# A change to a kernel

A Trainium2 kernel in Tile. Each change is traced through the code before it is run; then its result is given, and at the end why.

## The inputs

From the reference program:

~~~python
D_MODEL = 2048
BATCH = 1
SEQ = 128
DEPTH = 1
DEC_BATCH = 1
DEC_SEQ = 512
PAST_LEN = 128
GRID_W = 64
N_HEADS = 8
QK_NOPE_DIM = 128
ROPE_DIM = 64
V_DIM = 128
KV_RANK = 256
ATTN_W = N_HEADS * V_DIM
CONV_W = D_MODEL - ATTN_W
CONV_K = 3
Q_COLS = N_HEADS * (QK_NOPE_DIM + ROPE_DIM)
IN_COLS = Q_COLS + KV_RANK + ROPE_DIM + 3 * CONV_W
D_FF = -(-8 * D_MODEL // (3 * 256)) * 256
Q_BLOCK = 128
ROPE_THETA = 10000.0
EPS = 1e-6
kernel_name = "hybrid_mla_shortconv_diffusion_step"
_drawn_inputs = setup_inputs
def setup_inputs(seed: int = 0) -> dict:
    key = jax.random.key(seed)
    ks = jax.random.split(key, 24)
    f32 = jnp.float32
    def nrm(k, shape, s=1.0):
        return jax.random.normal(k, shape, f32) * s
    def gain(k, shape):
        return 1.0 + 0.05 * jax.random.normal(k, shape, f32)
    return {
        'x_prompt': nrm(ks[0], (BATCH, SEQ, D_MODEL)),
        'x_sample': nrm(ks[1], (DEC_BATCH, DEC_SEQ, D_MODEL)),
        'cache_ckv': nrm(ks[2], (DEC_BATCH, DEPTH, PAST_LEN, KV_RANK)),
        'cache_krope': nrm(ks[3], (DEC_BATCH, DEPTH, PAST_LEN, ROPE_DIM)),
        'c': nrm(ks[4], (DEC_BATCH, D_MODEL)),
        'c_ctx': nrm(ks[5], (D_MODEL,)),
        'w_ada': nrm(ks[6], (DEPTH, D_MODEL, 6 * D_MODEL), 0.5 * D_MODEL ** -0.5),
        'b_ada': nrm(ks[7], (DEPTH, 6 * D_MODEL), 0.02),
        'g_norm1': gain(ks[8], (DEPTH, D_MODEL)),
        'w_in': nrm(ks[9], (DEPTH, D_MODEL, IN_COLS), D_MODEL ** -0.5),
        'g_kv': gain(ks[10], (DEPTH, KV_RANK)),
        'w_uk': nrm(ks[11], (DEPTH, KV_RANK, N_HEADS, QK_NOPE_DIM), KV_RANK ** -0.5),
        'w_uv': nrm(ks[12], (DEPTH, KV_RANK, N_HEADS, V_DIM), KV_RANK ** -0.5),
        'w_conv': nrm(ks[13], (DEPTH, CONV_K, CONV_W), CONV_K ** -0.5),
        'g_attn_out': gain(ks[14], (DEPTH, ATTN_W)),
        'g_conv_out': gain(ks[15], (DEPTH, CONV_W)),
        'w_out': nrm(ks[16], (DEPTH, D_MODEL, D_MODEL), D_MODEL ** -0.5),
        'g_norm2': gain(ks[17], (DEPTH, D_MODEL)),
        'w_gate_up': nrm(ks[18], (DEPTH, D_MODEL, 2 * D_FF), D_MODEL ** -0.5),
        'w_down': nrm(ks[19], (DEPTH, D_FF, D_MODEL), D_FF ** -0.5),
        'g_final': gain(ks[20], (D_MODEL,)),
    }
def setup_inputs(seed=0):
    import zlib
    import numpy as np
    out = dict(_drawn_inputs(seed))
    spreads = {}
    factors = {'cache_krope': 3.351, 'g_attn_out': 5.654, 'g_conv_out': 5.62, 'g_norm2': 4.099}
    for name, (base, spread) in spreads.items():
        noise = np.random.default_rng([zlib.crc32(name.encode()), seed]).standard_normal(out[name].shape)
        drawn = base * np.exp(spread * noise) if base else spread * noise
        out[name] = __import__('jax').numpy.asarray(drawn.astype(out[name].dtype))
    for name, factor in factors.items():
        out[name] = (out[name] * factor).astype(out[name].dtype)
    return out
~~~

## The kernel

This version passes the check below. Lines that stand in the diff are not repeated here, as marked.

~~~python
from contextlib import ExitStack
import numpy as np
import concourse.bacc as bacc
import concourse.bass as bass
import concourse.tile as tile
from concourse import mybir
from concourse.bass_utils import run_bass_kernel_spmd
F32 = mybir.dt.float32
F32R = mybir.dt.float32r
AF = mybir.ActivationFunctionType
ALU = mybir.AluOpType
AX = mybir.AxisListType
P = 128
D = 2048
KT = D // P
NH = 8
NOPE = 128
ROPE = 64
KVR = 256
CW = 1024
DFF = 5632
NMID = DFF // P
CHUNK = 4
NCH = NMID // CHUNK
S = 512
C = 128
QK = NOPE + ROPE
# ... lines 28 to 40 stand in the diff
def build(nc, a):
    with tile.TileContext(nc) as tc, ExitStack() as es:
        pool = es.enter_context(tc.tile_pool(name="sb", bufs=1))
# ... lines 44 to 56 stand in the diff
        return psum.tile([P, 512], F32, name="psB", tag="psB", bufs=2)
    def sam(t):
# ... lines 59 to 81 stand in the diff
        if len(dims) == 2:
            ap = ap.rearrange("p (a b) -> p a b", a=dims[0])
        return ap
# ... lines 85 to 109 stand in the diff
        V.tensor_tensor(tt, oo, oo, op=ALU.mult)
# ... lines 111 to 160 stand in the diff
            T.transpose(pb[:, 256 + v * P:256 + (v + 1) * P], ev[:, v * P:(v + 1) * P], ident)
        col = pb[:, 256:512].rearrange("p (v j x) -> p j v x", v=2, j=4)[:, :, :, 0]
# ... lines 163 to 218 stand in the diff
        for q in range(4):
            i, o_ = 32 * q, 32 * (q ^ 1)
            V.tensor_tensor(t[o_:o_ + 32], sam(p)[i:i + 32], sin[i:i + 32], op=ALU.mult)
        V.tensor_tensor(sam(o), sam(o), t, op=ALU.add)
        A.copy(pro(o), pro(p))
        return o
    ckv_h, ckv_l = [R(F32R, (P, 640)) for _ in range(2)], [R(F32R, (P, 640)) for _ in range(2)]
    ckvp = pool.tile([P, 2, C], F32, name="ckvp")
    ssq = R()
    add_sq(ssq, part[0], True)
    add_sq(ssq, part[1], False)
    rk = rstd(ssq, KVR)
    ctx = cst("ctx", 2, P)
    for i in range(2):
        n = R()
        V.scalar_tensor_tensor(n, part[i], cst("gkv")[:, i:i + 1], rk, op0=ALU.mult, op1=ALU.mult)
        split(ckv_h[i][:, 0:128], ckv_l[i][:, 0:128], ctx[:, i, :])
        split(two(ckv_h[i][:, 128:640], 256), two(ckv_l[i][:, 128:640], 256), sam(n))
        A.copy(two(ckvp[:, i, :], 64), pro(n))
    nc.scalar.dma_start(a["o_ckv"], ckvp)
    kr_h, kr_l = R(F32R, (P, 640)), R(F32R, (P, 640))
    ko = rope(part[2])
    split(kr_h[:, 0:128], kr_l[:, 0:128], cst("ctxkr"))
# ... lines 242 to 309 stand in the diff
            pb = psB()
            pv = pb.rearrange("p (t e d) -> p t e d", t=2, e=2)
            for t in range(t0, t0 + n):
# ... lines 313 to 321 stand in the diff
        for r in range(2):
            T.matmul(pb[:, 0:256], ckvp[:, r, :], raw[:, 1, r, :], start=r == 0, stop=r == 1)
        vp = small([P, 256], "vp")
# ... lines 325 to 487 stand in the diff
    col = np.tile(np.arange(GRID_W, dtype=np.float32), rows)
    nf = ROPE // 4
    inv = np.float32(10000.0) ** (-np.arange(nf, dtype=np.float32) / np.float32(nf))
    ang = np.concatenate([row[:, None] * inv, col[:, None] * inv], axis=-1).astype(np.float32)
    cos, sin = np.cos(ang).T, np.sin(ang).T
    return np.ascontiguousarray(np.stack([np.concatenate([cos] * 4), np.concatenate([sin, -sin] * 2)])
                                .reshape(2, P, 2, 256).astype(np.float32))
def _arrays(i):
    i = {k: np.asarray(v) for k, v in i.items()}
    d = {}
    xs, xp = i["x_sample"][0], i["x_prompt"][0]
    x = np.concatenate([xs[:256], xp[:64], xs[256:], xp[64:]])
    d["x"] = np.ascontiguousarray(x.T.reshape(KT, P, 2, 320))
    dup = lambda v: np.repeat(_feat(v)[:, :, None], 2, axis=2).reshape(P, -1)
# ... lines 502 to 530 stand in the diff
    d["w_out"] = _cols(np.concatenate([wo[CW:], wo[:CW]]), KT)
    gu = i["w_gate_up"][0].reshape(D, 2, NMID, P).transpose(0, 2, 1, 3).reshape(D, -1)
    d["w_gu"] = _cols(gu, 2 * NMID)
# ... lines 534 to 540 stand in the diff
    aps = {n: nc.dram_tensor(n, v.shape, F32, kind="ExternalInput").ap() for n, v in arrays.items()}
    for n, s in _OUTS.items():
# ... lines 543 to 549 stand in the diff
    kr = np.ascontiguousarray(res["o_kr"].T)[None, None]
    return yp, ys, ckv, kr
~~~

## The check

Each version is built for the chip and then run in the instruction-level simulator with its race detector on. The run must end, and the outputs must be finite and agree with the reference within bounds. A version can fail by a data race, a semaphore race, a deadlock, NaN or inf, wrong values, a read of memory that it has not written, or a refusal by the build. The simulator fills memory that was never written with NaN and refuses most reads of bytes that still belong to an earlier tile. Tile gives a tile its slot at its first write; tiles of one tag take their slots in the order in which the code first writes them, while other ready work may be reordered; a deadlock over slots is found when the kernel is built. The race detector takes semaphore waits and drains, with what follows from them, as order. Queue order serves between TensorE's matmuls and transposes, except in the row-tile case below; on another engine it does not order a compute instruction's write after an earlier compute instruction's read, whatever the distance. It also counts as data races, when nothing orders them, two engines on one PSUM bank and 32-partition quadrant, reads included; two matmuls from different row tiles of one tiling mode into one bank and quadrant; and two Pool instructions in which different Q7 cores both read or both write the same 16 partitions, the cores being counted from each operand's start partition. A wait on an engine's compute instruction covers its earlier compute instructions. Most reads of SBUF or PSUM bytes last written under another tensor's name are refused, padding included.

## Change 1, to the kernel above

~~~diff
--- before.py
+++ after.py
@@ -28,13 +28,18 @@
 SCALE = QK ** -0.5
 EPS = 1e-6
 GRID_W = 64
-NR = 61
-NEARLY = 8
+NR = 63
+NFILL = 6
+NW = 4
+ADA_LOW = 400
+FILL_LOW = 600
+NEARLY = 10
+GROUPS = [[0]] + [[k, k + 1] for k in range(1, 15, 2)] + [[15]]
 _OFF = {}
 _n = 0
-for _name, _w in (("cc", 2 * KT), ("bada", 2 * 96), ("g1", 2 * KT), ("g2", 2 * KT), ("gkv", 2),
+for _name, _w in (("bada", 2 * 96), ("g1", 2 * KT), ("g2", 2 * KT), ("gkv", 2),
                   ("gattn", 8), ("gconv", 8), ("gfin", KT), ("wconv", 24), ("ident", P),
-                  ("ctx", 2 * P), ("ctxkr", P)):
+                  ("ctx", 2 * P), ("ctxkr", P), ("sel", 4)):
     _OFF[_name] = (_n, _n + _w)
     _n += _w
 NCONST = _n
@@ -44,13 +49,17 @@
         psum = es.enter_context(tc.tile_pool(name="ps", bufs=1, space=bass.MemoryType.PSUM))
         _emit(nc, tc, pool, psum, a)
 def _emit(nc, tc, pool, psum, a):
-    V, A, T = nc.vector, nc.scalar, nc.tensor
+    V, A, T, G = nc.vector, nc.scalar, nc.tensor, nc.gpsimd
     def R(dtype=F32, shape=(P, 2, 320), name="r"):
         return pool.tile(list(shape), dtype, name=name, tag="R", bufs=NR)
     def Wt(kind, shape, dtype):
-        return pool.tile(list(shape), dtype, name=kind, tag=kind, bufs=3)
+        return pool.tile(list(shape), dtype, name=kind, tag=kind, bufs=3 if kind == "wr" else NW)
     def small(shape, name, bufs=2, dtype=F32):
         return pool.tile(list(shape), dtype, name=name, tag=name, bufs=bufs)
+    def aw():
+        return pool.tile([P, 512], F32, name="aw", tag="aw", bufs=5)
+    def xin():
+        return pool.tile([P, 2, 320], F32, name="xin", tag="xin", bufs=3)
     def psA():
         return psum.tile([P, 2, 512], F32, name="psA", tag="psA", bufs=3)
     def psB():
@@ -59,23 +68,33 @@
         return t[:, :, 0:256]
     def pro(t):
         return t[:, :, 256:320]
+    def row(t):
+        return t[:, :, 0:320]
     def two(ap, n):
         return ap.rearrange("p (j n) -> p j n", j=2)
+    PARTS = ((0, sam), (1, pro))
     def split(hi, lo, src):
         A.copy(hi, src)
         V.tensor_tensor(lo, src, hi.bitcast(F32), op=ALU.subtract)
-    def load_split(src, shape):
+    def split_mul(hi, lo, src, s):
+        A.mul(hi, src, s)
+        V.scalar_tensor_tensor(lo, src, s, hi.bitcast(F32), op0=ALU.mult, op1=ALU.subtract)
+    def load(src, shape):
         raw = Wt("wr", shape, F32)
         nc.sync.dma_start(raw, src)
+        return raw
+    def wsplit(raw):
+        shape = raw.shape
         hi, lo = Wt("wh", shape, F32R), Wt("wl", shape, F32R)
         split(hi, lo, raw)
         return hi, lo
-    def mm3(out, wh, wl, xh, xl, first, last):
-        for i, (w, x) in enumerate(((wh, xh), (wh, xl), (wl, xh))):
-            for j in range(2):
-                T.matmul(out[:, j, 0:320], w, x[:, j, :], start=first and i == 0, stop=last and i == 2)
+    def mm3(out, w, x, first, last, n=320, halves=(0, 1)):
+        for i, (p, q) in enumerate(((0, 0), (0, 1), (1, 0))):
+            for j in halves:
+                T.matmul(out[:, j, 0:n], w[p], x[q][:, j, 0:n], start=first and i == 0, stop=last and i == 2)
+    cc = pool.tile([P, KT, 2], F32, name="cc")
+    nc.sync.dma_start(cc, a["cc"])
     const = pool.tile([P, NCONST], F32, name="const")
-    nc.sync.dma_start(const, a["const"])
     def cst(name, *dims):
         lo, hi = _OFF[name]
         ap = const[:, lo:hi]
@@ -85,25 +104,24 @@
     ident = cst("ident")
     bada = cst("bada", 96, 2)
     ones = pool.tile([P, P], F32, name="ones")
-    nc.gpsimd.memset(ones, 1.0)
+    G.memset(ones, 1.0)
     eps = pool.tile([P, 1], F32, name="eps")
-    nc.gpsimd.memset(eps, EPS)
+    G.memset(eps, EPS)
     sc = pool.tile([P, KT, 2], F32, name="sc")
-    A.activation(sc, cst("cc", KT, 2), AF.Silu)
     scp = R(F32, (P, KT, 32))
-    nc.gpsimd.memset(scp, 0.0)
+    G.memset(scp, 0.0)
+    A.activation(sc, cc, AF.Silu)
     A.copy(scp[:, :, 0:2], sc)
-    mod1 = pool.tile([P, 2, KT, 2], F32, name="mod1")
+    mod1 = pool.tile([P, KT, 2, 2], F32, name="mod1")
     mod2 = pool.tile([P, 64, 2], F32, name="mod2")
-    def rstd(ssq, width, out=None, sl=slice(0, 320)):
+    def rstd(ssq, width, halves=(0, 1), out=None):
         out = out or R()
-        n = sl.stop - sl.start
+        hs = slice(halves[0], halves[-1] + 1)
         ps = psA()
-        pv = ps[:, :, 0:n]
-        for j in range(2):
-            T.matmul(ps[:, j, 0:n], ones, ssq[:, j, sl], start=True, stop=True)
+        for j in halves:
+            T.matmul(ps[:, j, 0:320], ones, ssq[:, j, :], start=True, stop=True)
         v, t = R(), R()
-        vv, tt, oo = v[:, :, 0:n], t[:, :, 0:n], out[:, :, sl]
+        pv, vv, tt, oo = ps[:, hs, 0:320], v[:, hs, :], t[:, hs, :], out[:, hs, :]
         A.activation(tt, pv, AF.Ln, bias=eps, scale=1.0 / width)
         V.tensor_scalar(vv, pv, 1.0 / width, EPS, op0=ALU.mult, op1=ALU.add)
         A.activation(oo, tt, AF.Exp, scale=-0.5)
@@ -111,50 +129,47 @@
         V.scalar_tensor_tensor(tt, tt, -0.5, vv, op0=ALU.mult, op1=ALU.mult)
         V.scalar_tensor_tensor(oo, tt, 1.5, oo, op0=ALU.add, op1=ALU.mult)
         return out
-    def add_sq(acc, t, first):
+    def add_sq(acc, t, first, e=G):
         if first:
             A.activation(acc, t, AF.Square)
         else:
             q = R()
-            A.activation(q, t, AF.Square)
-            V.tensor_tensor(acc, acc, q, op=ALU.add)
+            qv = q if len(t.shape) == 3 else q[:, 0, :]
+            A.activation(qv, t, AF.Square)
+            e.tensor_tensor(acc, acc, qv, op=ALU.add)
     def ada1(g):
         pb = psB()
         for q in range(8):
-            w = pool.tile([P, 2, 512], F32, name="ada", tag="ada", bufs=3)
+            w = aw()
             nc.sync.dma_start(w, a["ada1"][g, q])
-            for kk in range(2):
-                k = 2 * q + kk
-                for j in range(4):
-                    T.matmul(pb[32 * j:32 * j + 32, 0:P], scp[:, k, :], w[:, kk, j * P:(j + 1) * P],
-                             start=k == 0, stop=k == KT - 1)
+            w = two(w, 256)
+            for j in range(4):
+                kk = j // 2
+                T.matmul(pb[32 * j:32 * j + 32, 0:P], scp[:, 2 * q + kk, :], w[:, kk, (j % 2) * P:(j % 2 + 1) * P],
+                         start=q == 0, stop=q == 7)
+        if g == 0:
+            nc.sync.dma_start(const, a["const"])
         ev = small([P, 256], "ev")
         A.copy(ev[:, 0:P], pb[:, 0:P])
-        T.transpose(pb[:, 256:384], ev[:, 0:P], ident)
-        col = pb[:, 256:384].rearrange("p (j x) -> p j x", x=32)[:, :, 0:2]
-        ks = slice(2 * g, 2 * g + 2)
-        V.tensor_tensor(mod1[:, 0, ks, :], col[:, 0:2, :], bada[:, ks, :], op=ALU.add)
-        t = small([P, 2, 2], "t22")
-        V.tensor_tensor(t, col[:, 2:4, :], bada[:, KT + 2 * g:KT + 2 * g + 2, :], op=ALU.add)
-        V.tensor_scalar(t, t, 1.0, None, op0=ALU.add)
-        V.tensor_tensor(mod1[:, 1, ks, :], t, cst("g1", KT, 2)[:, ks, :], op=ALU.mult)
+        T.matmul(pb[:, 256:260], ev[:, 0:P], cst("sel"), start=True, stop=True)
+        b = const[:, _OFF["bada"][0]:_OFF["bada"][0] + 64].rearrange("p (s k v) -> p k s v", s=2, v=2)[:, g]
+        V.tensor_tensor(mod1[:, g], two(pb[:, 256:260], 2), b, op=ALU.add)
+        V.scalar_tensor_tensor(mod1[:, g, 1], mod1[:, g, 1], 1.0, cst("g1", KT, 2)[:, g, :], op0=ALU.add, op1=ALU.mult)
     def ada2(b):
-        acc = pool.tile([P, 2, 512], F32, name="acc", tag="acc", bufs=1)
-        for q in range(8):
-            w = pool.tile([P, 2, 512], F32, name="ada", tag="ada", bufs=3)
-            nc.sync.dma_start(w, a["ada2"][b, q])
-            for kk in range(2):
-                k = 2 * q + kk
-                for v in range(2):
-                    if k == 0:
-                        V.tensor_scalar(acc[:, v, :], w[:, kk, :], sc[:, k, v:v + 1], None, op0=ALU.mult)
-                    else:
-                        V.scalar_tensor_tensor(acc[:, v, :], w[:, kk, :], sc[:, k, v:v + 1], acc[:, v, :],
-                                               op0=ALU.mult, op1=ALU.add)
+        acc = [R(F32, (P, 512)) for _ in range(2)]
+        for k in range(KT):
+            w = aw()
+            nc.sync.dma_start(w, a["ada2"][b, k])
+            for v in range(2):
+                if k == 0:
+                    V.tensor_scalar(acc[v], w, sc[:, k, v:v + 1], None, op0=ALU.mult)
+                else:
+                    V.scalar_tensor_tensor(acc[v], w, sc[:, k, v:v + 1], acc[v], op0=ALU.mult, op1=ALU.add)
         pb = psB()
-        for j in range(4):
-            T.matmul(pb[32 * j:32 * j + 32, 0:256], ones[:, 0:32], acc[:, :, j * P:(j + 1) * P],
-                     start=True, stop=True)
+        for v in range(2):
+            for j in range(4):
+                T.matmul(pb[32 * j:32 * j + 32, v * P:(v + 1) * P], ones[:, 0:32], acc[v][:, j * P:(j + 1) * P],
+                         start=True, stop=True)
         ev = small([P, 256], "ev")
         A.copy(ev, pb[:, 0:256])
         for v in range(2):
@@ -163,56 +178,72 @@
         fs = slice(4 * b, 4 * b + 4)
         V.tensor_tensor(mod2[:, fs, :], col, bada[:, 32 + 4 * b:36 + 4 * b, :], op=ALU.add)
         if 8 <= b < 12:
-            V.tensor_scalar(mod2[:, fs, :], mod2[:, fs, :], 1.0, None, op0=ALU.add)
             g = cst("g2", KT, 2)[:, 4 * (b - 8):4 * (b - 8) + 4, :]
-            V.tensor_tensor(mod2[:, fs, :], mod2[:, fs, :], g, op=ALU.mult)
+            V.scalar_tensor_tensor(mod2[:, fs, :], mod2[:, fs, :], 1.0, g, op0=ALU.add, op1=ALU.mult)
     todo2 = list(range(16))
     def ada2_some(n, upto=16):
         for _ in range(n):
             if todo2 and todo2[0] < upto:
-                ada2(todo2.pop(0))
+                with tc.high_priority(offset=-ADA_LOW):
+                    ada2(todo2.pop(0))
+    def modulate(xk, sh, sc_, hl=None):
+        hi, lo = hl or (R(F32R, (P, 2, 322)), R(F32R, (P, 2, 322)))
+        for v, f in PARTS:
+            split_mul(f(hi), f(lo), f(xk), sc_[:, v:v + 1])
+        split(hi[:, :, 320:322], lo[:, :, 320:322], sh.unsqueeze(2).broadcast_to([P, 2, 2]))
+        return hi, lo
+    def scaled(ps, r):
+        t, c2 = R(), small([P, 2], "c2", 4)
+        V.tensor_tensor(t, row(ps), r, op=ALU.mult)
+        V.tensor_copy(c2, ps[:, :, 320])
+        return t, c2
+    def finish(ps, r):
+        t, c2 = scaled(ps, r)
+        o = R()
+        for v, f in PARTS:
+            A.activation(f(o), f(t), AF.Identity, bias=c2[:, v:v + 1])
+        return o
+    hs = []
+    part = [None] * NEARLY
+    ssq = R()
     ada1(0)
-    xt = []
-    ssq = R()
-    for k in range(KT):
-        t = R()
-        nc.sync.dma_start(t, a["x"][k])
-        xt.append(t)
-        add_sq(ssq, t, k == 0)
+    xq = list(range(KT))
+    def load_x(n):
+        for _ in range(n):
+            if xq:
+                k = xq.pop(0)
+                t = xin()
+                nc.sync.dma_start(t, a["x"][k])
+                xt[k] = t
+                add_sq(ssq, t, k == 0)
+    xt = {}
+    load_x(1)
+    for gi, ks in enumerate(GROUPS):
+        ws = {}
+        for k in ks:
+            if k not in xt:
+                load_x(1)
+            hs.append(modulate(xt.pop(k), mod1[:, k, 0], mod1[:, k, 1]))
+            for i in range(2):
+                raw = load(a["w_early"][k, i], (P, 5, P))
+                ws[k, i] = R(F32R, (P, 5, P)), R(F32R, (P, 5, P))
+                split(*ws[k, i], raw)
+            if k + 1 < KT:
+                ada1(k + 1)
+        for m in range(NEARLY):
+            ps = psA()
+            for k in ks:
+                mm3(ps, [t[:, m % 5, :] for t in ws[k, m // 5]], hs[k], k == ks[0], k == ks[-1], 322)
+            if gi == 0:
+                part[m] = R(F32, (P, 2, 322))
+                V.tensor_copy(part[m], ps[:, :, 0:322])
+            else:
+                V.tensor_tensor(part[m], ps[:, :, 0:322], part[m], op=ALU.add)
     r1 = rstd(ssq, D)
-    def modulate(xk, r, sh, sc_):
-        xr, h = R(), R()
-        V.tensor_tensor(xr, xk, r, op=ALU.mult)
-        hi, lo = R(F32R), R(F32R)
-        for v, f in ((0, sam), (1, pro)):
-            A.activation(f(h), f(xr), AF.Identity, bias=sh[:, v:v + 1], scale=sc_[:, v:v + 1])
-        split(hi, lo, h)
-        return hi, lo
     cos, sin = R(F32, (P, 2, 256)), R(F32, (P, 2, 256))
-    hh, hl = [], []
-    part = [None] * NEARLY
-    for g in range(8):
-        if g + 1 < 8:
-            ada1(g + 1)
-        if g == 6:
-            nc.sync.dma_start(cos, a["rope"][0])
-            nc.sync.dma_start(sin, a["rope"][1])
-        for k in (2 * g, 2 * g + 1):
-            hi, lo = modulate(xt[k], r1, mod1[:, 0, k, :], mod1[:, 1, k, :])
-            hh.append(hi)
-            hl.append(lo)
-        ws = [load_split(a["w_early"][g, i], (P, 2, 4, P)) for i in range(2)]
-        for m in range(NEARLY):
-            wh, wl = ws[m // 4]
-            ps = psA()
-            for kk in range(2):
-                mm3(ps, wh[:, kk, m % 4, :], wl[:, kk, m % 4, :], hh[2 * g + kk], hl[2 * g + kk],
-                    kk == 0, kk == 1)
-            if g == 0:
-                part[m] = R()
-                V.tensor_copy(part[m], ps[:, :, 0:320])
-            else:
-                V.tensor_tensor(part[m], ps[:, :, 0:320], part[m], op=ALU.add)
+    nc.sync.dma_start(cos, a["rope"][0])
+    nc.sync.dma_start(sin, a["rope"][1])
+    part = [finish(p, r1) for p in part]
     def rope(p):
         o, t = R(), R(F32, (P, 2, 256))
         V.tensor_tensor(sam(o), sam(p), cos, op=ALU.mult)
@@ -242,68 +273,65 @@
     split(two(kr_h[:, 128:640], 256), two(kr_l[:, 128:640], 256), sam(ko))
     krp = [pool.tile([P, C], F32, name=f"krp{i}") for i in range(2)]
     for i in range(2):
-        nc.gpsimd.memset(krp[i], 0.0)
+        G.memset(krp[i], 0.0)
         A.copy(two(krp[i][64 * i:64 * i + 64, :], 64), pro(ko)[64 * i:64 * i + 64])
     nc.scalar.dma_start(a["o_kr"], krp[0][0:64, :])
     qr = [rope(part[3 + i]) for i in range(4)]
-    qn = [part[7]]
-    def proj(name, idx, xh, xl, ps):
-        for i in range(2):
-            wh, wl = load_split(a[name][idx, i], (P, 8, P))
+    qn = part[7:]
+    del part, cos, sin, ko
+    def proj(w, xs, pieces=(0, 1), n=320):
+        ps = psA()
+        for i in pieces:
+            raw = load(w[i], (P, 8, P))
             for kk in range(8):
-                k = 8 * i + kk
-                mm3(ps, wh[:, kk, :], wl[:, kk, :], xh[k], xl[k], k == 0, k == KT - 1)
-        return ps[:, :, 0:320]
+                if kk % 4 == 0:
+                    ws = wsplit(raw[:, kk:kk + 4, :])
+                mm3(ps, [t[:, kk % 4, :] for t in ws], xs[8 * i + kk], i == pieces[0] and kk == 0,
+                    i == pieces[-1] and kk == 7, n)
+        return ps
     wcv = cst("wconv", 8, 3)
     conv = []
     cssq = R()
     for c in range(8):
-        u = R()
-        A.copy(u, proj("w_rest", 3 * c, hh, hl, psA()))
-        pg = proj("w_rest", 3 * c + 1, hh, hl, psA())
+        u = finish(proj(a["w_rest"][3 * c], hs, n=322), r1)
+        t, c2 = scaled(proj(a["w_rest"][3 * c + 1], hs, n=322), r1)
         z, y = R(F32, (P, 640)), R(F32, (P, 640))
-        V.tensor_tensor(two(z[:, 0:S], 256), sam(pg), sam(u), op=ALU.mult)
-        V.tensor_tensor(two(z[:, S:640], 64), pro(pg), pro(u), op=ALU.mult)
+        for v, f, zz in ((0, sam, two(z[:, 0:S], 256)), (1, pro, two(z[:, S:640], 64))):
+            V.scalar_tensor_tensor(zz, f(t), c2[:, v:v + 1], f(u), op0=ALU.add, op1=ALU.mult)
         A.mul(y, z, wcv[:, c, 1:2])
         for lo, hi in ((0, S), (S, 640)):
             V.scalar_tensor_tensor(y[:, lo + 1:hi], z[:, lo:hi - 1], wcv[:, c, 0:1], y[:, lo + 1:hi],
                                    op0=ALU.mult, op1=ALU.add)
             V.scalar_tensor_tensor(y[:, lo:hi - 1], z[:, lo + 1:hi], wcv[:, c, 2:3], y[:, lo:hi - 1],
                                    op0=ALU.mult, op1=ALU.add)
-        pb_ = proj("w_rest", 3 * c + 2, hh, hl, psA())
+        t, c2 = scaled(proj(a["w_rest"][3 * c + 2], hs, n=322), r1)
         o = R()
-        V.tensor_tensor(sam(o), sam(pb_), two(y[:, 0:S], 256), op=ALU.mult)
-        V.tensor_tensor(pro(o), pro(pb_), two(y[:, S:640], 64), op=ALU.mult)
+        for v, f, yy in ((0, sam, two(y[:, 0:S], 256)), (1, pro, two(y[:, S:640], 64))):
+            V.scalar_tensor_tensor(f(o), f(t), c2[:, v:v + 1], yy, op0=ALU.add, op1=ALU.mult)
         conv.append(o)
         add_sq(cssq, o, c == 0)
         ada2_some(1)
-    for h in range(1, NH):
-        t = R()
-        A.copy(t, proj("w_rest", 23 + h, hh, hl, psA()))
-        qn.append(t)
+    for h in range(len(qn), NH):
+        qn.append(finish(proj(a["w_rest"][24 + h - (NEARLY - 7)], hs, n=322), r1))
         if h % 3 == 0:
             ada2_some(1)
-    del hh, hl
+    del hs
     def kv_pair(pr):
-        raw = Wt("wr", (P, 2, 2, 256), F32)
-        nc.sync.dma_start(raw, a["w_kv"][pr])
-        hi, lo = Wt("wh", (P, 2, 2, 256), F32R), Wt("wl", (P, 2, 2, 256), F32R)
-        split(hi, lo, raw)
-        res = []
-        for e in range(2):
+        raw = load(a["w_kv"][pr], (P, 2, 2, 256))
+        uk, uv = wsplit(raw[:, 0]), wsplit(raw[:, 1])
+        def keys(e):
             cs = slice(e * P, (e + 1) * P)
             ps = psA()
             for r in range(2):
-                mm3(ps, hi[:, 0, r, cs], lo[:, 0, r, cs], two(ckv_h[r], 320), two(ckv_l[r], 320),
-                    r == 0, r == 1)
+                mm3(ps, [t[:, r, cs] for t in uk], (two(ckv_h[r], 320), two(ckv_l[r], 320)), r == 0, r == 1)
             kh, kl = R(F32R), R(F32R)
-            split(kh, kl, ps[:, :, 0:320])
+            split(kh, kl, row(ps))
             pb = psB()
             for r in range(2):
                 T.matmul(pb[:, 0:C], raw[:, 0, r, cs], ckvp[:, r, :], start=r == 0, stop=r == 1)
-            kp = small([P, C], "kp", 4)
+            kp = small([P, C], "kp")
             A.copy(kp, pb[:, 0:C])
-            res.append([kh, kl, kp])
+            return kh, kl, kp
         vh, vl = [R(F32R, (P, 5, P)) for _ in range(2)], [R(F32R, (P, 5, P)) for _ in range(2)]
         for t0 in (0, 2, 4):
             n = min(2, 5 - t0)
@@ -313,9 +341,9 @@
                 out = pb[:, (t - t0) * 256:(t - t0 + 1) * 256]
                 ts = slice(t * P, (t + 1) * P)
                 for r in range(2):
-                    T.matmul(out, ckv_h[r][:, ts], hi[:, 1, r, :], start=r == 0, stop=False)
-                    T.matmul(out, ckv_h[r][:, ts], lo[:, 1, r, :], start=False, stop=False)
-                    T.matmul(out, ckv_l[r][:, ts], hi[:, 1, r, :], start=False, stop=r == 1)
+                    T.matmul(out, ckv_h[r][:, ts], uv[0][:, r, :], start=r == 0, stop=False)
+                    T.matmul(out, ckv_h[r][:, ts], uv[1][:, r, :], start=False, stop=False)
+                    T.matmul(out, ckv_l[r][:, ts], uv[0][:, r, :], start=False, stop=r == 1)
             for e in range(2):
                 split(vh[e][:, t0:t0 + n, :], vl[e][:, t0:t0 + n, :], pv[:, 0:n, e, :])
         pb = psB()
@@ -325,163 +353,226 @@
         A.copy(vp, pb[:, 0:256])
         qp = small([P, C], "qrp")
         A.mul(two(qp, 64), pro(qr[pr]), SCALE)
-        for e in range(2):
-            res[e] += [vh[e], vl[e], vp[:, e * P:(e + 1) * P], qp]
-        return res
+        return keys, [(vh[e], vl[e], vp[:, e * P:(e + 1) * P]) for e in range(2)], qp
     def q_split(h):
         pr, e = h // 2, h % 2
         qh, ql, qs = R(F32R, (P, S)), R(F32R, (P, S)), R(F32R, (P, S))
-        src = sam(qn[h])
-        A.activation(two(qh, 256), src, AF.Copy, scale=SCALE)
-        V.scalar_tensor_tensor(two(ql, 256), src, SCALE, two(qh, 256).bitcast(F32), op0=ALU.mult, op1=ALU.subtract)
+        split_mul(two(qh, 256), two(ql, 256), sam(qn[h]), SCALE)
         a0, b0 = 64 * e, 64 * (1 - e)
-        src = sam(qr[pr])[a0:a0 + 64]
-        hi = two(qs[a0:a0 + 64, :], 256)
-        A.activation(hi, src, AF.Copy, scale=SCALE)
-        V.scalar_tensor_tensor(two(qs[b0:b0 + 64, :], 256), src, SCALE, hi.bitcast(F32), op0=ALU.mult, op1=ALU.subtract)
+        split_mul(two(qs[a0:a0 + 64, :], 256), two(qs[b0:b0 + 64, :], 256), sam(qr[pr])[a0:a0 + 64], SCALE)
         qp = small([P, C], "qnp")
         A.mul(two(qp, 64), pro(qn[h]), SCALE)
         return qh, ql, qs, qp
-    def softmax(s, pr_, n):
+    anchor = [None, None]
+    def softmax(s, p):
         nm, sm = small([P, 1], "nm", 4), small([P, 1], "sm", 4)
-        if n == 640:
-            V.tensor_reduce(nm, s, axis=AX.XY, op=ALU.max, negate=True)
-        else:
-            V.tensor_reduce(nm, s, axis=AX.X, op=ALU.max, negate=True)
-        A.activation(pr_, s, AF.Exp, bias=nm, accum_out=sm)
+        anchor[1] = V.tensor_reduce(nm, s, axis=AX.XY if len(s.shape) == 3 else AX.X, op=ALU.max, negate=True)
+        anchor[0] = A.activation(p, s, AF.Exp, bias=nm, accum_out=sm)
         V.reciprocal(sm, sm)
-        V.tensor_scalar(pr_, pr_, sm, None, op0=ALU.mult)
+        A.mul(p, p, sm)
     attn = []
     assq = R()
-    def scores(h, kv, q):
-        kh, kl, kp, vh, vl, vp, qrp = kv
+    def scores(h, k, q, qrp, j):
+        kh, kl, kp = k
         qh, ql, qs, qnp = q
         out = []
-        for t in range(4):
+        for t in (2 * j, 2 * j + 1):
             ts = slice(t * P, (t + 1) * P)
             ps = psA()
             for i, (st, mv) in enumerate(((qh, kh), (qh, kl), (ql, kh), (qs, two(kr_h, 320)), (qs, two(kr_l, 320)))):
-                for j in range(2):
-                    T.matmul(ps[:, j, 0:320], st[:, ts], mv[:, j, :], start=i == 0, stop=i == 4)
+                for i2 in range(2):
+                    T.matmul(ps[:, i2, 0:320], st[:, ts], mv[:, i2, :], start=i == 0, stop=i == 4)
             p = R()
-            softmax(ps[:, :, 0:320], p, 640)
+            softmax(row(ps), p)
+            out.append(p.rearrange("p a b -> p (a b)"))
+        if j:
+            pb = psB()
+            T.matmul(pb[:, 0:C], qnp, kp, start=True, stop=False)
+            T.matmul(pb[:, 0:C], qrp, krp[h % 2], start=False, stop=True)
+            p = small([P, C], "pp")
+            softmax(pb[:, 0:C], p)
             out.append(p)
-        pb = psB()
-        T.matmul(pb[:, 0:C], qnp, kp, start=True, stop=False)
-        T.matmul(pb[:, 0:C], qrp, krp[h % 2], start=False, stop=True)
-        p = small([P, C], "pp")
-        softmax(pb[:, 0:C], p, C)
-        out.append(p)
         return out
-    def values(h, kv, pr_):
-        kh, kl, kp, vh, vl, vp, qrp = kv
-        o = R()
+    def values(h, v, j, p):
+        vh, vl, vp = v
+        if j == 0:
+            attn.append(R())
+        o = attn[h]
         po = psA()
-        for kt in range(5):
+        for k0 in (0, 2, 4):
+            n = min(2, 5 - k0)
             pb = psB()
-            for t in range(4):
-                T.transpose(pb[:, t * P:(t + 1) * P], pr_[t].rearrange("p a b -> p (a b)")[:, kt * P:(kt + 1) * P], ident)
-            ph, pl = R(F32R, (P, S)), R(F32R, (P, S))
-            split(ph, pl, pb)
-            for i, (st, mv) in enumerate(((vh, ph), (vh, pl), (vl, ph))):
-                T.matmul(po[:, 0, :], st[:, kt, :], mv, start=kt == 0 and i == 0, stop=kt == 4 and i == 2)
-        pb = psB()
-        T.transpose(pb[:, 0:C], pr_[4], ident)
-        pt = small([P, C], "pt")
-        A.copy(pt, pb[:, 0:C])
-        T.matmul(po[:, 1, 0:C], vp, pt, start=True, stop=True)
-        A.copy(sam(o), two(po[:, 0, :], 256))
-        A.copy(pro(o), two(po[:, 1, 0:C], 64))
-        attn.append(o)
-        add_sq(assq, o, h == 0)
-    kvs = {}
-    kvs[0] = kv_pair(0)
+            for k in range(n):
+                for t in range(2):
+                    T.transpose(pb[:, k * 256 + t * P:k * 256 + (t + 1) * P], p[t][:, (k0 + k) * P:(k0 + k + 1) * P], ident)
+            ph, pl = R(F32R, (P, 2, 256)), R(F32R, (P, 2, 256))
+            split(ph[:, 0:n, :], pl[:, 0:n, :], two(pb, 256)[:, 0:n, :])
+            for k in range(n):
+                for i, (st, mv) in enumerate(((vh, ph), (vh, pl), (vl, ph))):
+                    T.matmul(po[:, 0, 0:256], st[:, k0 + k, :], mv[:, k, :], start=k0 + k == 0 and i == 0,
+                             stop=k0 + k == 4 and i == 2)
+        A.copy(o[:, j, 0:256], po[:, 0, 0:256])
+        if j:
+            pb = psB()
+            T.transpose(pb[:, 0:C], p[2], ident)
+            pt = small([P, C], "pt")
+            A.copy(pt, pb[:, 0:C])
+            T.matmul(po[:, 1, 0:C], vp, pt, start=True, stop=True)
+            A.copy(pro(o), two(po[:, 1, 0:C], 64))
+            add_sq(assq, o, h == 0)
+    def gains(ts, g):
+        res = []
+        for i, t in enumerate(ts):
+            hl = R(F32R), R(F32R)
+            split_mul(*hl, t, g[:, i:i + 1])
+            res.append(hl)
+        return res
+    rc = rstd(cssq, CW)
+    ns = gains(conv, cst("gconv"))
+    del conv
+    x1 = []
+    def add_gated(ps, r, m, base):
+        t = R()
+        V.tensor_tensor(t, row(ps), r, op=ALU.mult)
+        for v, f in PARTS:
+            V.scalar_tensor_tensor(f(x1[m]), f(t), mod2[:, m, v:v + 1], f(base), op0=ALU.mult, op1=ALU.add)
+    def out_conv(m):
+        xk = xin()
+        nc.sync.dma_start(xk, a["x"][m])
+        ps = proj(a["w_out"][m], ns, (0,))
+        x1.append(R())
+        add_gated(ps, rc, m, xk)
     prev = None
+    kv = kv_pair(0)
+    k, q = kv[0](0), q_split(0)
     for h in range(NH):
-        q = q_split(h)
-        pr_ = scores(h, kvs[h // 2][h % 2], q)
-        if h % 2 == 0 and h // 2 + 1 < NH // 2:
-            kvs[h // 2 + 1] = kv_pair(h // 2 + 1)
-        if prev is not None:
-            values(*prev)
-        prev = (h, kvs[h // 2][h % 2], pr_)
-        if h % 3 == 2:
-            ada2_some(1)
+        for j in range(2):
+            p = scores(h, k, q, kv[2], j)
+            v = kv[1][h % 2]
+            if j and h + 1 < NH:
+                with tc.issue_after(anchor[0].ins), tc.issue_after(anchor[1].ins):
+                    if h % 2:
+                        kv = kv_pair(h // 2 + 1)
+                    k, q = kv[0]((h + 1) % 2), q_split(h + 1)
+            if prev is not None:
+                values(*prev)
+            prev = (h, v, j, p)
+        with tc.high_priority(offset=-FILL_LOW):
+            if len(x1) < NFILL:
+                out_conv(len(x1))
     values(*prev)
-    nh, nl = [], []
-    for ts, gname, sq in ((conv, "gconv", cssq), (attn, "gattn", assq)):
-        r = rstd(sq, CW)
-        for i in range(8):
-            n, hi, lo = R(), R(F32R), R(F32R)
-            V.scalar_tensor_tensor(n, ts[i], cst(gname)[:, i:i + 1], r, op0=ALU.mult, op1=ALU.mult)
-            split(hi, lo, n)
-            nh.append(hi)
-            nl.append(lo)
-    ada2_some(4, 4)
-    x1 = []
+    ns += gains(attn, cst("gattn"))
+    del attn
+    ada2_some(16, 12)
+    ra = rstd(assq, CW)
     ssq = R()
+    hs = []
     for m in range(KT):
-        xk = R()
-        nc.sync.dma_start(xk, a["x"][m])
-        ps = proj("w_out", m, nh, nl, psA())
-        o = R()
-        for v, f in ((0, sam), (1, pro)):
-            V.scalar_tensor_tensor(f(o), f(ps), mod2[:, m, v:v + 1], f(xk), op0=ALU.mult, op1=ALU.add)
-        x1.append(o)
-        add_sq(ssq, o, m == 0)
-        if m % 3 == 2:
-            ada2_some(1)
-    del nh, nl, conv, attn
-    ada2_some(16, 12)
+        if m >= len(x1):
+            out_conv(m)
+        add_gated(proj(a["w_out"][m], ns, (1,)), ra, m, x1[m])
+        add_sq(ssq, x1[m], m == 0)
+        hs.append(modulate(x1[m], mod2[:, 16 + m, :], mod2[:, 32 + m, :]))
+    del ns
     r2 = rstd(ssq, D)
-    hh, hl = [], []
+    def gate(ps, r=None):
+        s = R()
+        if r is None:
+            A.activation(s, row(ps), AF.Silu)
+        else:
+            t, c2 = scaled(ps, r)
+            for v, f in PARTS:
+                A.activation(f(s), f(t), AF.Silu, bias=c2[:, v:v + 1])
+        return s
+    def up(s, ps, r=None):
+        if r is None:
+            V.tensor_tensor(s, row(ps), s, op=ALU.mult)
+        else:
+            t, c2 = scaled(ps, r)
+            for v, f in PARTS:
+                V.scalar_tensor_tensor(f(s), f(t), c2[:, v:v + 1], f(s), op0=ALU.add, op1=ALU.mult)
+        hl = R(F32R), R(F32R)
+        split(*hl, s)
+        return hl
+    ps3 = [psA() for _ in range(3)]
+    for i in range(2):
+        raw = [load(a["w_gu"][m, i], (P, 8, P)) for m in range(3)]
+        for kk in range(8):
+            k = 8 * i + kk
+            if kk % 4 == 0:
+                ws = [wsplit(t[:, kk:kk + 4, :]) for t in raw]
+            for m in range(3):
+                mm3(ps3[m], [w[:, kk % 4, :] for w in ws[m]], hs[k], k == 0, k == KT - 1, 322)
     for k in range(KT):
-        hi, lo = modulate(x1[k], r2, mod2[:, 16 + k, :], mod2[:, 32 + k, :])
-        hh.append(hi)
-        hl.append(lo)
+        xr, h = R(), R()
+        V.tensor_tensor(xr, x1[k], r2, op=ALU.mult)
+        for v, f in PARTS:
+            A.activation(f(h), f(xr), AF.Identity, bias=mod2[:, 16 + k, v:v + 1], scale=mod2[:, 32 + k, v:v + 1])
+        split(row(hs[k][0]), row(hs[k][1]), h)
+    mids = [up(gate(ps3[0], r2), ps3[1], r2)]
+    s1 = gate(ps3[2], r2)
+    del ps3
     def mid(m):
-        pg = proj("w_gu", 2 * m, hh, hl, psA())
-        s = R()
-        A.activation(s, pg, AF.Silu)
-        pu = proj("w_gu", 2 * m + 1, hh, hl, psA())
-        V.tensor_tensor(s, pu, s, op=ALU.mult)
-        hi, lo = R(F32R), R(F32R)
-        split(hi, lo, s)
-        return hi, lo
-    fssq = R()
-    def down(c, mids):
-        for mp in range(8):
-            wh, wl = load_split(a["w_down"][c, mp], (P, 2, CHUNK, P))
+        s = s1 if m == 1 else gate(proj(a["w_gu"][2 * m], hs))
+        return up(s, proj(a["w_gu"][2 * m + 1], hs))
+    def add_down(ps, m, js):
+        for v, cs in ((0, slice(0, 256)), (1, slice(256, 320))):
+            V.scalar_tensor_tensor(x1[m][:, js, cs], ps[:, js, cs], mod2[:, 48 + m, v:v + 1], x1[m][:, js, cs],
+                                   op0=ALU.mult, op1=ALU.add)
+    def down(c, mids, mps):
+        for mp in mps:
+            raw = load(a["w_down"][c, mp], (P, 2, CHUNK, P))
             for e in range(2):
-                m = 2 * mp + e
                 ps = psA()
+                ws = wsplit(raw[:, e])
                 for kk in range(CHUNK):
-                    mm3(ps, wh[:, e, kk, :], wl[:, e, kk, :], mids[kk][0], mids[kk][1], kk == 0, kk == CHUNK - 1)
-                pv = ps[:, :, 0:320]
-                for v, f in ((0, sam), (1, pro)):
-                    V.scalar_tensor_tensor(f(x1[m]), f(pv), mod2[:, 48 + m, v:v + 1], f(x1[m]),
-                                           op0=ALU.mult, op1=ALU.add)
-                if c == NCH - 1:
-                    add_sq(fssq, x1[m], m == 0)
-    prev = None
+                    mm3(ps, [t[:, kk, :] for t in ws], mids[kk], kk == 0, kk == CHUNK - 1)
+                add_down(ps, 2 * mp + e, slice(0, 2))
     for c in range(NCH):
-        mids = [mid(CHUNK * c)]
-        ada2_some(4)
-        if prev is not None:
-            down(c - 1, prev)
+        last = c == NCH - 1
+        if c > 0:
+            mids = [mid(CHUNK * c)]
+            down(c - 1, prev, range(4 if last else 8))
+        else:
+            ada2_some(16)
         mids += [mid(CHUNK * c + i) for i in range(1, CHUNK)]
+        if last:
+            down(c - 1, prev, range(4, 8))
         prev = mids
-    del hh, hl
-    down(NCH - 1, prev)
-    rf = rstd(fssq, D)
+    ws = []
+    for mp in range(8):
+        raw = load(a["w_down"][NCH - 1, mp], (P, 2, CHUNK, P))
+        for e in range(2):
+            hl = [t.rearrange("p a b -> p (a b)")[:, 0:512].rearrange("p (k m) -> p k m", m=P) for t in hs[2 * mp + e]]
+            split(*hl, raw[:, e])
+            ws.append(hl)
+    fssq, rf = R(), R()
+    def out_y(m, j):
+        o = R(F32, (P, 320))
+        V.scalar_tensor_tensor(o, x1[m][:, j, :], cst("gfin")[:, m:m + 1], rf[:, j, :], op0=ALU.mult, op1=ALU.mult)
+        nc.sync.dma_start(a["o_y"][m, j], o)
+    for j in range(2):
+        for m in range(KT):
+            ps = psA()
+            for kk in range(CHUNK):
+                mm3(ps, [w[:, kk, :] for w in ws[m]], mids[kk], kk == 0, kk == CHUNK - 1, halves=(j,))
+            add_down(ps, m, slice(j, j + 1))
+            add_sq(fssq[:, j, :], x1[m][:, j, :], m == 0, V)
+            if j:
+                out_y(m, 0)
+        rstd(fssq, D, (j,), rf)
     for m in range(KT):
-        o = R()
-        V.scalar_tensor_tensor(o, x1[m], cst("gfin")[:, m:m + 1], rf, op0=ALU.mult, op1=ALU.mult)
-        nc.sync.dma_start(a["o_y"][m], o)
+        out_y(m, 1)
 def _cols(w, m):
     return np.ascontiguousarray(w.reshape(2, 8, P, m, P).transpose(3, 0, 2, 1, 4))
 def _feat(v):
     return v.reshape(-1, P).T
+def _select():
+    s = np.zeros((P, 4), np.float32)
+    for j in range(4):
+        for v in range(2):
+            s[32 * j + v, 2 * (j % 2) + v] = 1.0
+    return s
 def _tables():
     rows = S // GRID_W
     row = np.repeat(np.arange(rows, dtype=np.float32), GRID_W)
@@ -502,29 +593,30 @@
     ctxT = i["cache_ckv"][0, 0].T
     krT = i["cache_krope"][0, 0].T
     d["const"] = np.ascontiguousarray(np.concatenate([
-        np.stack([_feat(i["c"][0]), _feat(i["c_ctx"])], axis=2).reshape(P, -1),
         dup(i["b_ada"][0]), dup(i["g_norm1"][0]), dup(i["g_norm2"][0]),
         _feat(i["g_kv"][0]), _feat(i["g_attn_out"][0]), _feat(i["g_conv_out"][0]), _feat(i["g_final"]),
         i["w_conv"][0].T.reshape(8, P, 3).transpose(1, 0, 2).reshape(P, -1),
         np.eye(P, dtype=np.float32),
         ctxT.reshape(2, P, P).transpose(1, 0, 2).reshape(P, -1),
         np.concatenate([krT, krT]),
+        _select(),
     ], axis=1))
+    d["cc"] = np.ascontiguousarray(np.stack([_feat(i["c"][0]), _feat(i["c_ctx"])], axis=2))
     wa = i["w_ada"][0]
-    sh, scl = wa[:, :D].reshape(8, 2, P, 8, 256), wa[:, D:2 * D].reshape(8, 2, P, 8, 256)
-    d["ada1"] = np.ascontiguousarray(np.concatenate([sh, scl], axis=4).transpose(3, 0, 2, 1, 4))
-    d["ada2"] = np.ascontiguousarray(wa[:, 2 * D:].reshape(8, 2, P, 16, 512).transpose(3, 0, 2, 1, 4))
+    d["ada1"] = np.ascontiguousarray(wa[:, :2 * D].reshape(8, 2, P, 2, KT, P).transpose(4, 0, 2, 1, 3, 5)
+                                     .reshape(KT, 8, P, 2, 256))
+    d["ada2"] = np.ascontiguousarray(wa[:, 2 * D:].reshape(KT, P, 16, 512).transpose(2, 0, 1, 3))
     w = i["w_in"][0]
     o1 = NH * QK
     o2 = o1 + KVR
     o3 = o2 + ROPE
     heads = w[:, :o1].reshape(D, NH, QK)
     kr = w[:, o2:o3]
-    early = np.concatenate([w[:, o1:o2], kr, kr, heads[:, :, NOPE:].reshape(D, -1), heads[:, 0, :NOPE]], axis=1)
-    d["w_early"] = np.ascontiguousarray(early.reshape(8, 2, P, 2, 4, P).transpose(0, 3, 2, 1, 4, 5))
+    early = np.concatenate([w[:, o1:o2], kr, kr, heads[:, :, NOPE:].reshape(D, -1), heads[:, :NEARLY - 7, :NOPE].reshape(D, -1)], axis=1)
+    d["w_early"] = np.ascontiguousarray(early.reshape(KT, P, 2, 5, P).transpose(0, 2, 1, 3, 4))
     bg, cg, u = (w[:, o3 + n * CW:o3 + (n + 1) * CW].reshape(D, 8, P) for n in range(3))
     trip = np.stack([u, cg, bg], axis=2).reshape(D, -1)
-    d["w_rest"] = _cols(np.concatenate([trip, heads[:, 1:, :NOPE].reshape(D, -1)], axis=1), 31)
+    d["w_rest"] = _cols(np.concatenate([trip, heads[:, NEARLY - 7:, :NOPE].reshape(D, -1)], axis=1), 39 - NEARLY)
     uk, uv = i["w_uk"][0].reshape(2, P, 4, 256), i["w_uv"][0].reshape(2, P, 4, 256)
     d["w_kv"] = np.ascontiguousarray(np.stack([uk, uv]).transpose(3, 2, 0, 1, 4))
     wo = i["w_out"][0]
@@ -534,7 +626,7 @@
     d["w_down"] = np.ascontiguousarray(i["w_down"][0].reshape(NCH, CHUNK, P, 8, 2, P).transpose(0, 3, 2, 4, 1, 5))
     d["rope"] = _tables()
     return d
-_OUTS = {"o_y": (KT, P, 2, 320), "o_ckv": (P, 2, C), "o_kr": (ROPE, C)}
+_OUTS = {"o_y": (KT, 2, P, 320), "o_ckv": (P, 2, C), "o_kr": (ROPE, C)}
 def kernel(**inputs):
     arrays = _arrays(inputs)
     nc = bacc.Bacc("TRN2", target_bir_lowering=False, num_devices=1, dynamic_dma_scratch_size=1024)
@@ -543,7 +635,7 @@
         aps[n] = nc.dram_tensor(n, s, F32, kind="ExternalOutput").ap()
     build(nc, aps)
     res = run_bass_kernel_spmd(nc, [arrays], core_ids=[0]).results[0]
-    y = res["o_y"].reshape(D, 2, 320)
+    y = res["o_y"].transpose(0, 2, 1, 3).reshape(D, 2, 320)
     ys = np.ascontiguousarray(y[:, :, :256].reshape(D, S).T)[None]
     yp = np.ascontiguousarray(y[:, :, 256:].reshape(D, C).T)[None]
     ckv = np.ascontiguousarray(res["o_ckv"].transpose(2, 1, 0).reshape(C, KVR))[None, None]
~~~

### Trace

1. The hunks in order.
 - Constants: `NR` goes 61 to 63, `NEARLY` 8 to 10, and `GROUPS` and `sel` are new. `cc` leaves `const`.
 - Pools: `wh`/`wl` get 4 buffers, `aw` 5, `xin` 3.
 - Helpers: `split_mul`, `load`, `wsplit`, `mm3` with `n` and `halves`. `rstd` takes halves, `add_sq` takes an engine.
 - `ada1` works per k tile and selects by a matmul. `ada2` accumulates in two `R` tiles.
 - Early projection: `modulate` no longer applies the norm. Shift columns 320:322 are carried, and `finish`/`scaled` apply r afterwards.
 - `proj` allocates its own PSUM and splits weights by four. The conv loop uses `scaled`.
 - Attention runs in query halves with `issue_after`. `out_conv` is filler.
 - Output projection: `gains`, `add_gated`, and a `modulate` inside the m loop.
 - FFN: first three matmul groups on unnormalised `hs`, last `down` by halves, `o_y` relaid.
 - Host: `w_early`, `ada1`, `ada2`, `w_rest`, `cc`, `o_y` layouts.

2. SBUF bytes: does the growth of `R` overflow?
 - The largest `R` tile becomes 2*322*4 = 2576, padded 2592, and 63*2592 = 163296. Before it was 61*2560 = 156160, so +7136.
 - `wh`+`wl`: 24576 to 16384, −8192. `ada` 12288 plus `acc` 4096 become `aw` 10240, −6144. `xin` adds 7680.
 - `const` goes from 858 to 830 words, 3456 to 3328 padded, and `cc` adds 128: 0 net. `kp` goes 4 to 2 buffers, −1024. `c2` adds 128 and `t22` loses 64.
 - Net: 7136−8192−6144+7680−1024+128−64 = −480. The total is smaller than the passing one, so space closes.

3. PSUM: `psA` is 3*2 banks and `psB` 2*1, which makes 8. `n=322` stays inside a 512-word bank. `ps3` holds all three `psA` slots, but `r2 = rstd(ssq, D)` writes its own `psA` before them in code order, and the `gate` reads end them before the next `proj`. Closed.

4. Algebra of the shift columns: does `c2[:, v]` hold the shift of stream v? `sh.unsqueeze(2).broadcast_to([P, 2, 2])` puts `sh[:, v]` at `hi[:, j=v, 320:322]`. So `ps[:, :, 320]` is W·sh for v = j, and `A.activation(f(o), f(t), AF.Identity, bias=c2[:, v:v + 1])` adds the right one. Since r scales token columns, it commutes with W. Closed.

5. `ada1`: the `sel` matmul. `ev` row 32j+v holds modulation v of block j. `sel` sends j=0 and j=2 to column v, j=1 and j=3 to column 2+v. `kk = j // 2` with `w[:, kk, (j % 2) * P...]` means j=0,2 are the even and odd k halves of the shift, j=1,3 those of the scale. The sums are right. `const` is loaded in `ada1(0)` before `ident` or `sel` is read. Closed.

6. `R` slots, early phase, in code order. At group [13, 14]: `hs` 30, `part` 10, `ws` 8, `ssq`, `scp`: 50, plus the `q` of `add_sq`. Below 63. During the conv loop, last trip: `hs` 32, `r1`, `ckv` 4, `kr` 2, `qr` 4, `qn` 3, `cssq`, `conv` 7, that is 54, plus at most u, t, z, y = 58. While `qn` is finished: 59 with seven, plus t and o = 61. These fit.

7. `R` slots, attention. At h=5, j=1: `ckv` 4, `kr` 2, `qr` 1, `qn` 2, `rc` 1, `ns` 16, `assq` 1, `attn` 5, `x1` 5 = 37. Both kv pairs' v tiles add at most 8, two p sets 4, next k and q 5 = 54 at most; `values` adds `attn[5]`, ph and pl = 57 at most. Fits. `issue_after` points to anchors earlier in the code, so it makes no cycle.

8. `R` slots, output projection. The lines:
 `ns += gains(attn, cst("gattn"))`, then
 `for m in range(KT): ... out_conv(m) ... add_gated(proj(a["w_out"][m], ns, (1,)), ra, m, x1[m]) ... hs.append(modulate(x1[m], ...))`, then `del ns`.
 Question: do `ns`, `x1` and `hs` fit together?
 - `gains` makes two tiles for each of 8 + 8 inputs, so `ns` holds 32. `proj` over piece 1 reads `ns[8..15]` at every m, and `out_conv(m)` reads `ns[0..7]` for m = 6..15. None of the 32 can be released before m = 15.
 - `x1` is read until the end of the kernel. `modulate` is called with `hl=None`, so each m takes two fresh tiles, read much later in the gate/up matmuls.
 - `rc`, `ra` and `ssq` also live through the loop.

9. By hand. Entering the loop: 32 + 6 (`x1` from six `out_conv` calls) + `rc` + `ra` = 40, and `ssq` is written at m=0: 41.
 - After m=0: 41 + 2 = 43. After m=5: 41 + 12 = 53.
 - m=6 adds `x1[6]` and two `hs` tiles: 56. m=7: 59. m=8: 62.
 - m=9: `add_gated` writes `t`, the 63rd slot. Then `V.scalar_tensor_tensor(f(x1[m]), f(t), ...)` must first write `x1[9]` while `t` is still being read: a 64th slot.
 No tile can leave. `t` waits on this instruction, `ns`, `rc`, `ra` and `ssq` wait on m = 10..15, `hs` and the finished `x1` wait on code after the loop.

10. Could reordering rescue it? Slots go out at first write and, within the tag, in code order, so later `x1[10..15]` stand behind `x1[9]`, and the m=10..15 projections that would free `ns` need their own `t` from the same tag. Even with every transient gone, 32 + 15 + 30 = 77 tiles are wanted when m=15 begins, against `bufs=NR` of 63. The `del ns` after the loop only drops Python names; release follows the last accessor. The suspicion stands.

11. Remaining places. `hs` reuse for `w_down` views takes 512 of 644 words of each tile, written before read. `ada2_some(16, 12)` supplies shift2 and scale2 (blocks 4 to 11) before `modulate` reads `mod2[:, 16 + m]`, and blocks 12 to 15 come at c=0 before `add_down`. `G.tensor_tensor(acc, acc, qv)` touches SBUF only, as the Trainium skill requires of GpSimd, and its operands start at the same partition. The last `out_y` needs only the half of `rf` written by `rstd(fssq, D, (j,), rf)`. No other fault.

12. Weighing: operands, layouts and space close. The slot demand in the output projection exceeds 63 on every schedule, first at m=9, so the build should find instructions waiting on slots that only later instructions release. The forecast is a deadlock found at build time.

Verdict before the run: it deadlocks (chance of passing: 4 in 100).

### Result

The version deadlocked.

~~~text
DeadlockException: Deadlock detected!
Tile aw_12068 (needed by I-12069, InstDMACopy from kernel.py::162) is waiting for a slot of tag 'aw' (without tag= or offset=, a tile's tag is its name) of pool 'sb' (bufs=5); all of that tag's slots are held by aw_12048, aw_12052, aw_12056, aw_12060, aw_12064.
Tile xin_10987 (needed by I-10988, InstDMACopy from kernel.py::441) is waiting for a slot of tag 'xin' (without tag= or offset=, a tile's tag is its name) of pool 'sb' (bufs=3); all of that tag's slots are held by xin_10567, xin_10707, xin_10847.
Tile r_10628 (needed by I-10631, InstTensorScalarPtr from kernel.py::438) is waiting for a slot of tag 'R' of pool 'sb' (bufs=63); all of that tag's slots are held by r_10065, r_10066, r_10139, r_10140, r_10208, r_10279, r_10280, r_10348, r_10419, r_10420, r_10488, r_10559, r_10560, r_10629, r_7140, r_7152, r_7153, r_7156, r_7157, r_7160, r_7161, r_7164, r_7165, r_7168, r_7169, r_7172, r_7173, r_7176, r_7177, r_7180, r_7181, r_7498, r_7835, r_8108, r_8447, r_8720, r_9059, r_9498, r_9499, r_9502, r_9503, r_9506, r_9507, r_9510, r_9511, r_9514, r_9515, r_9518, r_9519, r_9522, r_9523, r_9526, r_9 [cut]
Tile psA_10849 (needed by I-10856, InstMatmult from kernel.py::94) is waiting for a slot of tag 'psA' (without tag= or offset=, a tile's tag is its name) of pool 'ps' (bufs=3); all of that tag's slots are held by psA_10633, psA_10709, psA_10773.
Tile wh_10992 (needed by I-10994, InstTensorCopy from kernel.py::77) is waiting for a slot of tag 'wh' (without tag= or offset=, a tile's tag is its name) of pool 'sb' (bufs=4); all of that tag's slots are held by wh_10852, wh_10880, wh_10916, wh_10944.
Tile wr_11194 (needed by I-11195, InstDMACopy from kernel.py::84) is waiting for a slot of tag 'wr' (without tag= or offset=, a tile's tag is its name) of pool 'sb' (bufs=3); all of that tag's slots are held by wr_10990, wr_11054, wr_11130.
[cut]
~~~

## Trying a fix

Step 9 found it: `r_10628` is its 64th slot, the `x1[9]` that line 438 writes, and the held `r_10629` is its `t`; the other waits shown follow. The repair here keeps the 32 `hs` tiles from overlapping `ns`, so `modulate` goes after the loop.

~~~diff
--- before.py
+++ after.py
@@ -473,4 +473,5 @@
         add_gated(proj(a["w_out"][m], ns, (1,)), ra, m, x1[m])
         add_sq(ssq, x1[m], m == 0)
+    for m in range(KT):
         hs.append(modulate(x1[m], mod2[:, 16 + m, :], mod2[:, 32 + m, :]))
     del ns
~~~

The loop now wants 32 `ns`, 16 `x1`, `rc`, `ra` and `ssq`, 51 slots plus transients; afterwards `ns` frees 32 for `hs`. A tight spot follows: in the last chunk `hs`, `x1`, `prev` and `mids` total 64. The remaining `down` takes no new `R` tile and can run first, freeing `prev`, so that should close. Numerical faults that the deadlock hid remain the main risk. Chance of passing: 82 in 100.

The patched version passed the check.

The pass confirms that moving `modulate` behind the loop cures the slot fault without a chip run of the patched version, and that the 64 counted for the last chunk resolved in this build. The patch gives up making `hs` during the output projection; the early gate/up matmuls on unnormalised `hs` stay. Modulating only the first few trips inside the loop would keep part of that overlap, but this was not tested.

## Why change 1 failed

The rule is tile lifetime against `bufs`: a slot returns after its tile's last accessor, and a first write that finds none waits. If every holder is freed only by instructions that must themselves wait for that write, no schedule exists; later code that does not depend on the write can run first, as the last chunk's `down` can. It comes from the code and the message. The earlier kernel also held 32 and 16 tiles here, but built `hh` and `hl` after `del nh, nl`, behind the last read of those operands.

On a chip. The build stops while the instructions are being ordered, so no program exists and nothing reaches a chip.

The trace in hindsight. Steps 8 to 10 decided it, with the count trip by trip; the patched version bears them out, since moving one call past the loop was enough.

The recount gives the same 41, 53, 56, 59 and 62, and 77 wanted when m = 15 begins. The −480 bytes and, as upper bounds, step 7's totals 54 and 57 also hold. Step 6 left out the two `R` tiles that `ada2` now takes for `acc`: with them its 58 becomes 60 and its 61 becomes 63, which still fits. Step 11 credits blocks 4 to 11 to `ada2_some(16, 12)`; ten earlier calls already did blocks 0 to 9, so it does only 10 and 11. Step 3 says that the `gate` reads end the three `ps3` tiles; `ps3[1]` is read in `up`, still before the next `proj`. None of these slips touches the verdict.

The failing build settled the slot question. The lines of steps 3 to 5 and 11 first ran in the patched version, whose pass agrees with their conclusions that these places are sound. No step rested on left-out lines.

To carry over. When a change creates a consumer's operands inside the loop that still reads the producer's operands, count the tag's live tiles trip by trip, including the output and its temporary, against `bufs`; a `del` after the loop releases nothing inside it. Where the count exceeds `bufs`, look for a holder whose last accessor does not wait for the missing slot; only without one is it a deadlock.
